# A change to a kernel

A Trainium2 kernel in raw Bass. Each change is traced through the code before it is run; then its result is given, and at the end why.

## The inputs

From the reference program:

~~~python
D_MODEL = 1024
BATCH = 1
SEQ = 256
DEPTH = 2
D_MIX = D_MODEL
MLA_HEADS = 8
NOPE_DIM = 64
ROPE_DIM = 32
V_DIM = 64
QK_DIM = NOPE_DIM + ROPE_DIM
Q_RANK = 256
KV_RANK = 128
MLA_WIDTH = MLA_HEADS * V_DIM
LRU_WIDTH = D_MIX - MLA_WIDTH
LRU_BLOCKS = 8
LRU_BLOCK = LRU_WIDTH // LRU_BLOCKS
CONV_WIDTH = 4
LRU_C = 8.0
IN_SPLITS = (Q_RANK, Q_RANK + KV_RANK, Q_RANK + KV_RANK + ROPE_DIM,
             Q_RANK + KV_RANK + ROPE_DIM + LRU_WIDTH)
IN_COLS = Q_RANK + KV_RANK + ROPE_DIM + 2 * LRU_WIDTH
D_FF = 2816
N_EXPERTS = 8
TOP_K = 2
D_FF_EXPERT = 3584
N_DENSE = (DEPTH + 1) // 2
N_MOE = DEPTH // 2
ROPE_THETA = 10000.0
Q_BLOCK = 128
EPS = 1e-6
kernel_name = "hymba_mla_rglru_moe_adaln_trunk"
~~~

The reference program's inputs, by name, type and shape:

~~~text
x: float32 [1, 256, 1024]
c: float32 [1, 1024]
positions: int32 [1, 256]
w_ada: float32 [2, 2, 1024, 3072]
b_ada: float32 [2, 2, 3072]
norm_gain: float32 [2, 2, 1024]
w_in: float32 [2, 1024, 1440]
latent_gain: float32 [2, 384]
w_q_up: float32 [2, 256, 768]
w_kv_up: float32 [2, 128, 1024]
q_gain: float32 [2, 96]
k_gain: float32 [2, 96]
conv_w: float32 [2, 4, 512]
conv_b: float32 [2, 512]
w_a: float32 [2, 8, 64, 64]
b_a: float32 [2, 512]
w_x: float32 [2, 8, 64, 64]
b_x: float32 [2, 512]
lru_lambda: float32 [2, 512]
out_gain: float32 [2, 1024]
w_out: float32 [2, 1024, 1024]
ffn_w_gate: float32 [1, 1024, 2816]
ffn_w_up: float32 [1, 1024, 2816]
ffn_w_down: float32 [1, 2816, 1024]
router_w: float32 [1, 1024, 8]
moe_w_gate: float32 [1, 8, 1024, 3584]
moe_w_up: float32 [1, 8, 1024, 3584]
moe_w_down: float32 [1, 8, 3584, 1024]
~~~

## The kernel

This version passes the check below. Parts that the changes do not touch are left out, as marked.

~~~python
from contextlib import ExitStack
import numpy as np
import concourse.bass as bass
from concourse import mybir
from concourse.alu_op_type import AluOpType as ALU
F32 = mybir.dt.float32
F32R = mybir.dt.float32r
I32 = mybir.dt.int32
U32 = mybir.dt.uint32
ACT = mybir.ActivationFunctionType
AX = mybir.AxisListType.X
P = 128
# ... lines 13 to 16 left out
FT = 2
EFT = 4
SLOTS = 7
SPLITS = 3
# ... lines 21 to 25 left out
def trunk(nc, x_in, c_in, pos_in, w_ada, b_ada, norm_gain, w_in, latent_gain, w_q_up, w_kv_up, q_gain, k_gain,
          conv_w, conv_b, w_a, b_a, w_x, b_x, lru_lambda, out_gain, w_out, ffn_gate, ffn_up, ffn_down,
          router_w, moe_gate, moe_up, moe_down, out):
    _, SEQ, D = x_in.shape
    DEPTH = w_ada.shape[0]
    IN_COLS = w_in.shape[2]
# ... lines 32 to 35 left out
    QK = q_gain.shape[1]
# ... lines 37 to 39 left out
    H = w_q_up.shape[2] // QK
    V = w_kv_up.shape[2] // H - NOPE
    D_FF = ffn_gate.shape[2]
# ... lines 43 to 46 left out
    KD = D // P
    LT = LRU // P
    FW = FT * P
    CHUNKS = D_FF // FW
    EW = EFT * P
    ECHUNKS = D_FFE // EW
    SCALE = float(QK) ** -0.5
    assert NT == 2 and KD == 8 and LT == 4 and H == 8 and V == 64 and D_FF % FW == 0 and D_FFE % EW == 0
    assert DEPTH == 2 and Q_RANK == 256 and KV_RANK == 128
    inv_freq = [float(np.float32(1e4) ** np.float32(-2 * i / ROPE)) for i in range(HALF)]
# ... lines 57 to 62 stand in the diff
                sems[name] = ctx.enter_context(nc.semaphore(name))
            return sems[name]
        ps = ctx.enter_context(nc.psum_tensor("ps", [P, 8, 512], F32))
        PIECE = KD * EW
        HALFP = PIECE // 2
        arena = sb("arena", SLOTS * PIECE)
        CELL = 3 * D
        CELLS = SLOTS * PIECE // CELL
# ... lines 71 to 78 stand in the diff
        iota = sb("iota", SEQ)
        colA = sb("colA", 126)
        colB = sb("colB", 96)
        adav = sb("adav", 4 * 24)[:, :].rearrange("p (a n) -> p a n", a=4)
        adaA = sb("adaA", 4 * KD)[:, :].rearrange("p (a n) -> p a n", a=4)
        cact = sb("cact", KD)
        hb = sb("hb", 16)
        m2ls = sb("m2ls", 2 * LT)
        st = sb("st", 48)
        rs = sb("rs", 48)
        mx = sb("mx", 2 * H)
        den = sb("den", 2 * H)
        mark = sb("mark", 16)
# ... lines 92 to 103 stand in the diff
            if len(dims) == 1:
                return v
            names = "abcd"[:len(dims)]
            return v.rearrange(f"p ({' '.join(names)}) -> p {' '.join(names)}",
                               **{k: d for k, d in zip(names[1:], dims[1:])})
        xn = part(F, 0, NT, D)
        gr = part(F, 0, LT, SEQ)
        cT = part(F, 1024, 3, SEQ)
        xp = part(F, 1792, LT, SEQ + TAPS - 1)
        mask = part(F, 2828, SEQ)
        gains = part(F, 3084, 4, QK)
        cs = part(F, 3468, NT, 2, HALF)
        rw = part(F, 3532, KD, NE)
# ... lines 117 to 137 left out
        rope_tmp = part(work, 17728, 4, H, HALF)
        qT = hT
# ... lines 140 to 147 stand in the diff
        sel = part(F, 3072, NT, P)
        swT = part(F, 3328, NT * P)
        ynat = hT[:, 0:KD // 2, :].rearrange("p k n -> p (k n)")
        gate_cols = ynat.rearrange("p (k n) -> p k n", k=KD)
        gate_row = hT[:, KD // 2:KD, :].rearrange("p k n -> p (k n)")
        pos_i = sb("pos_i", NT, I32)
        pos_f = sb("pos_f", NT)
        ivf = part(work, 2 * P, HALF)
# ... lines 156 to 197 stand in the diff
        pieces.append(("d", ECHUNKS - 1))
        NP = len(pieces)
# ... lines 200 to 228 stand in the diff
        def bank2(b, n=2):
            return ps[:, b:b + n, :].rearrange("p b n -> p (b n)")
        up_done = {c: 2 * pieces.index(("u", c)) + 1 for c in range(ECHUNKS)}
        turn_after = {up_done[c] + 2: c for c in range(ECHUNKS)}
        silu_after = {j: c for c, j in up_done.items()}
# ... lines 234 to 239 stand in the diff
                at = piece_slot(i) * PIECE
                es = bass.ds(e, 1)
                if kind == "d":
                    src = moe_down[0, es, c * EW:(c + 1) * EW, :].rearrange("e (f p) n -> p (e f) n", p=P)
                    dst = part(arena, at, EFT, D)
                else:
                    w = moe_gate if kind == "g" else moe_up
                    src = w[0, es, :, c * EW:(c + 1) * EW].rearrange("e (k p) f -> p (e k) f", p=P)
                    dst = part(arena, at, KD, EW)
                sp.dma_start(dst, src).then_inc(sem(f"piece{piece_slot(i)}_in"), 16)
            for kind, a, i, cell, waits in fills:
                for name, value in waits:
                    sp.wait_ge(sem(name), value)
# ... lines 253 to 272 stand in the diff
                        pair = w[a].rearrange("(i two) r c -> two r i c", two=2)
# ... lines 274 to 285 stand in the diff
                    piece(i, e)
            rest(0, 0, SLOTS, NP)
            sp.wait_ge(sem("meta"), 1)
            passes = sp.value_load(meta[0:1, 4 * NE:4 * NE + 1], min_val=NE, max_val=2 * NE)
            with sp.Fori(1, passes) as p:
                e = sp.value_load(meta[0:1, bass.ds(p, 1)], min_val=0, max_val=NE - 1)
                rest(p, e, 0, NP)
            sp.wait_ge(sem("x_final"), 1)
            sp.dma_start(out[0].rearrange("(t p) d -> p t d", p=P), x[:, :, :]).then_inc(sem("out"), 16)
            sp.wait_ge(sem("out"), 16)
        @block.gpsimd
        def _(pool):
            g = nc.gpsimd
            g.memset(ident[:, :], 0.0).then_inc(sem("g0"), 1)
            g.memset(ones[:, :], 1.0).then_inc(sem("g0"), 1)
# ... lines 301 to 303 left out
            for i, f in enumerate(inv_freq):
# ... lines 305 to 311 left out
                            pattern=[[-1, P]], channel_multiplier=1).then_inc(sem("consts"), 1)
            g.iota(iota[:, :], pattern=[[1, SEQ]], base=0, channel_multiplier=0,
# ... lines 314 to 321 stand in the diff
                    else:
                        g.tensor_scalar(w, w, cact[:, k:k + 1], 0.0, ALU.mult, ALU.add).then_inc(sem("g_prod"), 1)
                        pool.wait_ge(sem("g_prod"), n - a + 1)
                        g.tensor_tensor(w, w, prev, ALU.add).then_inc(sem("ada_step1"), 1)
                    pool.wait_ge(sem("ada_step1"), n + 1)
# ... lines 327 to 347 stand in the diff
            tr = nc.tensor.transpose
            def ada_reduce(a):
                if a == 0:
# ... lines 351 to 360 stand in the diff
                for j in range(KD):
# ... lines 362 to 365 left out
            def h_ready(n):
                pe.wait_ge(sem("hT_act"), n + 1)
                pe.wait_ge(sem("hT_dve"), n + 1)
            def residual_transposes(n):
                pe.wait_ge(sem("yg"), n + 1)
# ... lines 371 to 373 left out
                                  ident[:, :])
# ... lines 375 to 383 stand in the diff
                    for k in range(KD):
                        last = mm(ps[:, 4 + t, 0:LAT], hT[:, k, t * P:(t + 1) * P], win(k, 0, LAT),
                                  start=(k == 0), stop=(k == KD - 1))
                    last.then_inc(sem("lat_ps"), 1)
                for part_, b0 in ((0, 6), (1, 0)):
                    for i in range(LT):
                        c0 = LAT + part_ * LRU + i * P
                        for k in range(KD):
                            last = mm(ps[:, b0 + i // 2, (i % 2) * SEQ:(i % 2 + 1) * SEQ], win(k, c0, c0 + P),
                                      hT[:, k, :], start=(k == 0), stop=(k == KD - 1))
                    last.then_inc(sem("rec_ps"), 1)
                last = mm(ps[:, 3, 0:1], ident[:, :], zero[:, 0:1], start=True, stop=True)
                last.then_inc(sem("z_done"), 1)
# ... lines 397 to 403 left out
                wait_fill(pe, "small", l, 0)
# ... lines 405 to 434 left out
                last.then_inc(sem("rg_ps"), 1)
# ... lines 436 to 458 left out
                for h in range(H):
                    last = mm(ps[:, 6, h * V:(h + 1) * V], PT[:, 0, h, :], v_sb[:, 0, h * V:(h + 1) * V],
# ... lines 461 to 463 left out
                for i in range(LT):
                    last = mm(ps[:, 2, 0:SEQ], ones[:, :], la[:, i, :], start=(i == 0), stop=(i == LT - 1))
                last.then_inc(sem("rss_ps"), 1)
                pe.wait_ge(sem("on"), l + 1)
                for i in range(LT):
                    for t in range(NT):
                        last = tr(ps[:, i // 2, (i % 2) * SEQ + t * P:(i % 2) * SEQ + (t + 1) * P],
# ... lines 471 to 477 stand in the diff
                                  parts[k // 3][:, k % 3, j * P:(j + 1) * P], mT[:, k, :],
# ... lines 479 to 515 stand in the diff
                for t in range(NT):
                    for k in range(KD):
                        last = mm(ps[:, 4, t * NE:(t + 1) * NE], hT[:, k, t * P:(t + 1) * P], rw[:, k, :],
                                  start=(k == 0), stop=(k == KD - 1))
                last.then_inc(sem("lg_ps"), 1)
                for t in range(NT):
                    for j in range(KD):
                        last = tr(ps[:, 2 * t + j // 4, (j % 4) * P:(j % 4 + 1) * P], hT[:, j, t * P:(t + 1) * P],
# ... lines 524 to 526 left out
                mm(ps[:, 5, 0:NE], tri, rs[:, 0:NE], start=True, stop=True)
                mm(ps[:, 5, NE:2 * NE], ones[:, :], rs[:, 0:NE], start=True, stop=False)
                mm(ps[:, 5, NE:2 * NE], tri, rs[:, NE:2 * NE], start=False, stop=True)
                mm(ps[:, 6, 0:NE], ones[:, :], rs[:, 0:NE], start=True, stop=False)
                mm(ps[:, 6, 0:NE], ones[:, :], rs[:, NE:2 * NE], start=False, stop=True).then_inc(sem("rank_ps"), 1)
# ... lines 532 to 545 left out
            def one_pass(p):
# ... lines 547 to 560 left out
                def triple(out_, xh, xl, at, n, first, last_):
                    b, c0 = at
                    h, lo = wh[:, b, c0:c0 + n], wl[:, b, c0:c0 + n]
                    mm(out_, xh, h, start=first, stop=False, skip_group_check=True)
                    mm(out_, xh, lo, start=False, stop=False, skip_group_check=True)
                    return mm(out_, xl, h, start=False, stop=last_, skip_group_check=True)
                for j in range(HP):
                    kind, c = pieces[j // 2]
# ... lines 569 to 601 left out
            pe.wait_ge(sem("rowsA_in"), 16 * 9)
# ... lines 603 to 613 left out
        def _(act):
            A = nc.scalar.activation
            r = rowsA
            s = sem("rowsA_in")
            act.dma_start(r[C0:C0 + 8, :], c_in[0].rearrange("(j p) -> j p", p=P)).then_inc(s, 16)
            act.dma_start(r[NG:NG + 32, :], norm_gain.rearrange("l s (j p) -> (l s j) p", p=P)).then_inc(s, 16)
# ... lines 620 to 623 left out
            for at, v in ((CB, conv_b), (BA, b_a), (BX, b_x), (LM, lru_lambda)):
                act.dma_start(r[at:at + 8, :], v.rearrange("l (j p) -> (l j) p", p=P)).then_inc(s, 16)
            act.dma_start(pos_i[:, :], pos_in[0].rearrange("(t p) -> p t", p=P),
# ... lines 627 to 634 stand in the diff
            A(m2ls[:, :], colA[:, LM:LM + 8], ACT.Abs).then_inc(sem("a_set"), 1)
            act.wait_ge(sem("a_set"), 2)
            A(m2ls[:, :], m2ls[:, :], ACT.Exp, scale=-1.0).then_inc(sem("a_set"), 1)
            act.wait_ge(sem("ang"), 1)
            A(cs.rearrange("p t i n -> p i t n"), ang, ACT.Sin).then_inc(sem("cs"), 1)
            roots = [0]
            def root(n):
# ... lines 642 to 648 stand in the diff
                    act.wait_ge(sem("x_new"), n)
# ... lines 650 to 655 stand in the diff
                    last = A(hT[:, j, :], ps[:, j // 2, (j % 2) * SEQ:(j % 2 + 1) * SEQ], ACT.Identity,
                             bias=adav[:, n, j:j + 1], scale=adaA[:, n, j:j + 1])
                last.then_inc(sem("hT_act"), 1)
            def gate_evac(n):
# ... lines 660 to 666 stand in the diff
                    act.wait_ge(sem("lat_ps"), 2 * l + t + 1)
                    for i, (a, b) in enumerate(((0, Q_RANK), (Q_RANK, Q_RANK + KV_RANK), (Q_RANK + KV_RANK, LAT))):
                        last = A(cn[:, t, a:b], ps[:, 4 + t, a:b], ACT.Square, accum_out=st[:, 3 * t + i:3 * t + i + 1])
# ... lines 670 to 673 left out
                A(xp[:, :, TAPS - 1:], bank2(6).rearrange("p (i n) -> p i n", i=LT), ACT.Copy).then_inc(sem("xp"), 1)
                act.wait_ge(sem("rec_ps"), 2 * l + 2)
                A(gr, bank2(0).rearrange("p (i n) -> p i n", i=LT), ACT.Copy).then_inc(sem("rec_sb"), 1)
                act.wait_ge(sem("rec_sb"), l + 1)
                A(lq, gr, ACT.Square).then_inc(sem("g_sq"), 1)
# ... lines 679 to 699 left out
                A(lq, lq, ACT.Tanh, scale=GELU_B).then_inc(sem("g_tanh"), 1)
# ... lines 701 to 706 left out
                act.wait_ge(sem("rg_ps"), l + 1)
# ... lines 708 to 717 left out
                for n, (buf, keys) in enumerate(((s1, SEQ), (s0, P))):
                    act.wait_ge(sem("nmax"), 2 * l + n + 1)
                    for h in range(H):
                        last = A(buf[:, h, :], buf[:, h, :], ACT.Exp, bias=mx[:, n * H + h:n * H + h + 1],
                                 scale=SCALE, accum_out=den[:, n * H + h:n * H + h + 1])
                    last.then_inc(sem("p"), 1)
                act.wait_ge(sem("pT_ps"), 2 * l + 1)
                A(PT[:, 1, :, :].rearrange("p h n -> p (h n)"), bank2(2), ACT.Copy).then_inc(sem("pT_a"), 1)
                act.wait_ge(sem("pT_ps"), 2 * l + 2)
                A(PT[:, 0, :, :].rearrange("p h n -> p (h n)"), bank2(0), ACT.Copy).then_inc(sem("pT_a"), 1)
                act.wait_ge(sem("lq_free"), l + 1)
                A(lq, la, ACT.Sqrt).then_inc(sem("lroot"), 1)
                act.wait_ge(sem("rec"), l + 1)
                A(la, lx, ACT.Square).then_inc(sem("recsq"), 1)
                act.wait_ge(sem("o_sb"), l + 1)
                for t in range(NT):
                    last = A(PT[:, t, 0:H // 2, :].rearrange("p h n -> p (h n)"),
# ... lines 735 to 739 left out
                A(rbc, rbc, ACT.Sqrt).then_inc(sem("rbc_root"), 1)
                act.wait_ge(sem("onT_ps"), l + 1)
                for i in range(2):
                    last = A(mT[:, i, :], ps[:, 0, i * SEQ:(i + 1) * SEQ], ACT.Copy,
                             scale=colA[:, OG + 8 * l + i:OG + 8 * l + i + 1])
                last.then_inc(sem("mT_a"), 1)
# ... lines 746 to 759 stand in the diff
                act.wait_ge(sem("hnat_ps"), 1)
                A(hnat[:, 0, :], bank2(0), ACT.Copy).then_inc(sem("hnat"), 1)
                act.wait_ge(sem("w_dif"), 1)
                A(st[:, 8:10], st[:, 8:10], ACT.Exp).then_inc(sem("w_exp"), 1)
# ... lines 764 to 767 left out
            def one_pass(p):
                def high(j):
                    i = j // 2
                    act.wait_ge(sem(f"piece{piece_slot(i)}_in"), 16 * (NP // SLOTS * p + i // SLOTS + 1))
                    act.wait_ge(sem("w_used"), p * HP + j + 1)
                    A(wh[:, j % SPLITS, :], piece_half(j), ACT.Copy).then_inc(sem("w_hi"), 1)
# ... lines 774 to 780 left out
                A(swT, ps[:, 6, 0:NT * P], ACT.Copy).then_inc(sem("swT"), 1)
                high(2)
                for j in range(HP):
                    if j in silu_after:
                        c = silu_after[j]
                        act.wait_ge(sem("w_used"), p * HP + j + 1 + SPLITS)
                        A(e_tg, ps[:, 2 * (c % 2), :], ACT.Tanh, scale=0.5).then_inc(sem("e_tanh"), 1)
# ... lines 788 to 800 left out
        def _(dve):
            v = nc.vector
            chain = [0]
            def link(ins):
                chain[0] += 1
                ins.then_inc(sem("dve"), 1)
                dve.wait_ge(sem("dve"), chain[0])
# ... lines 808 to 814 left out
            v.tensor_copy(colA[:, :], ps[:, 0, 0:126])
            v.tensor_copy(colB[:, :], ps[:, 0, P:P + 96]).then_inc(sem("cols_in"), 1)
            dve.wait_ge(sem("cols_in"), 1)
            link(v.tensor_scalar(hb[:, :], colA[:, BA:BA + 16], 0.5, None, ALU.mult))
            dve.wait_ge(sem("a_set"), 3)
            link(v.tensor_scalar(cact[:, :], cact[:, :], 0.5, 0.5, ALU.mult, ALU.add))
            link(v.tensor_tensor(cact[:, :], cact[:, :], colA[:, C0:C0 + KD], ALU.mult))
# ... lines 822 to 829 stand in the diff
                    last = v.scalar_tensor_tensor(out=w, in0=w, scalar=cact[:, i:i + 1], in1=prev, op0=ALU.mult,
                                                  op1=ALU.add)
                last.then_inc(sem("ada_step0"), 1)
                dve.wait_ge(sem("ada_step0"), i + 1)
# ... lines 834 to 866 left out
                    v.tensor_copy(mark[:, 5:6], cact[:, 0:1]).then_inc(sem("ang"), 1)
# ... lines 868 to 874 stand in the diff
                    dve.wait_ge(sem("x_in"), 16)
# ... lines 876 to 886 stand in the diff
                    last = v.tensor_scalar(hT[:, j, :], ps[:, j // 2, (j % 2) * SEQ:(j % 2 + 1) * SEQ],
                                           adaA[:, n, j:j + 1], adav[:, n, j:j + 1], ALU.mult, ALU.add)
                last.then_inc(sem("hT_dve"), 1)
            def residual(n):
                for j in range(KD // 2, KD):
                    last = v.tensor_scalar(ygT[:, j, :], ps[:, 4 + j // 2, (j % 2) * SEQ:(j % 2 + 1) * SEQ],
                                           adav[:, n, 16 + j:17 + j], None, ALU.mult)
                link(last)
                dve.wait_ge(sem("yg_a"), n + 1)
                v.tensor_copy(mark[:, 7:8], cact[:, 0:1]).then_inc(sem("yg"), 1)
# ... lines 897 to 914 left out
            def mixer(l):
# ... lines 916 to 931 left out
                if l == 0:
                    dve.wait_ge(sem("gains_in"), 64)
# ... lines 934 to 944 left out
                for w in range(TAPS):
                    for i in range(LT):
                        col = colA[:, CW + 16 * l + 4 * w + i:CW + 16 * l + 4 * w + i + 1]
                        src = xp[:, i, w:w + SEQ]
# ... lines 949 to 958 left out
                for t, (bq, bk) in enumerate(((4, 2), (6, 0))):
# ... lines 960 to 963 left out
                    v.tensor_reduce(st[:, H:2 * H], sqq[:, :, NOPE:QK], AX, ALU.add).then_inc(sem("sq_used"), 1)
# ... lines 965 to 971 left out
                    for half in range(2):
                        hs = slice(4 * half, 4 * half + 4)
# ... lines 974 to 1040 left out
                for i in range(LT):
                    v.scalar_tensor_tensor(out=mT[:, LT + i, :], in0=lx[:, i, :],
                                           scalar=colA[:, OG + 8 * l + LT + i:OG + 8 * l + LT + i + 1], in1=rbc,
                                           op0=ALU.mult, op1=ALU.mult)
                dve.wait_ge(sem("onT_ps"), l + 1)
                for i in range(2, LT):
                    last = v.tensor_scalar(mT[:, i, :], ps[:, 1, (i - 2) * SEQ:(i - 1) * SEQ],
                                           colA[:, OG + 8 * l + i:OG + 8 * l + i + 1], None, ALU.mult)
                link(last)
                dve.wait_ge(sem("mT_a"), l + 1)
                v.tensor_copy(mark[:, 9:10], cact[:, 0:1]).then_inc(sem("mT"), 1)
# ... lines 1052 to 1067 stand in the diff
                dve.wait_ge(sem("lg_ps"), 1)
                lg = st[:, 16:32]
                link(v.tensor_copy(lg, ps[:, 4, 0:NT * NE]))
                for t in range(NT):
                    top = part(F, 2560 + 64 * t, 8)
                    idx = part(F, 2568 + 64 * t, 8).bitcast(U32)
                    idf = part(F, 2576 + 64 * t, 8)
                    one = part(F, 2584 + 64 * t, 2, 8)
# ... lines 1076 to 1140 left out
            def one_pass(p, e, second):
                def low(j):
                    dve.wait_ge(sem("w_hi"), p * HP + j + 1)
                    v.tensor_tensor(wl[:, j % SPLITS, :], piece_half(j), wh[:, j % SPLITS, :].bitcast(F32),
                                    ALU.subtract).then_inc(sem("w_lo"), 1)
# ... lines 1146 to 1151 left out
                for half in range(2):
                    dve.wait_ge(sem("hT_hi"), 2 * p + half + 1)
                    v.tensor_tensor(hTl[:, half * 4:half * 4 + 4, :].rearrange("p k n -> p (k n)"), ps[:, half, :],
                                    hTh[:, half * 4:half * 4 + 4, :].rearrange("p k n -> p (k n)").bitcast(F32),
                                    ALU.subtract).then_inc(sem("hT_lo"), 1)
# ... lines 1157 to 1180 left out
                dve.wait_ge(sem("w_used"), (p + 1) * HP + SPLITS)
# ... lines 1182 to 1197 left out
def kernel(**inputs):
# ... lines 1199 to 1202 left out
    for name in _INS:
        a = np.ascontiguousarray(inputs[name])
        arrays[f"in_{name}"] = a
        args.append(nc.dram_tensor(f"in_{name}", a.shape, mybir.dt.from_np(a.dtype), kind="ExternalInput").ap())
    shape = arrays["in_x"].shape
    args.append(nc.dram_tensor("out_x", shape, F32, kind="ExternalOutput").ap())
# ... lines 1209 to 1211 left out
~~~

## The check

Each version is built for the chip and then run in the instruction-level simulator with its race detector on. The run must end, and the outputs must be finite and agree with the reference within bounds. A version can fail by a data race, a semaphore race, a deadlock, NaN or inf, wrong values, a read of memory that it has not written, or a refusal by the build. The simulator fills memory that was never written with NaN and refuses most reads of bytes that still belong to an earlier tile.

## Change 1, to the kernel above

~~~diff
--- before.py
+++ after.py
@@ -57,6 +57,10 @@
     with ExitStack() as ctx:
         def sb(name, cols, dt=F32):
             return ctx.enter_context(nc.sbuf_tensor(name, [P, cols], dt))
+        def two_views(name, cols):
+            with nc.sbuf_tensor(f"{name}_r", [P, cols], F32R) as rounded:
+                pass
+            return sb(name, cols), rounded
         sems = {}
         def sem(name):
             if name not in sems:
@@ -71,8 +75,8 @@
         WORK0 = 3
         work = arena[:, WORK0 * CELL:CELLS * CELL]
         x = sb("x", NT * D)[:, :].rearrange("p (t d) -> p t d", t=NT)
-        hT = sb("hT", KD * SEQ)[:, :].rearrange("p (k n) -> p k n", k=KD)
-        F = sb("F", 3724)
+        hT, hTr = (v[:, :].rearrange("p (k n) -> p k n", k=KD) for v in two_views("hT", KD * SEQ))
+        F, Fr = two_views("F", 3724)
         ident = sb("ident", P)
         ones = sb("ones", P)
         zero = sb("zero", 2)
@@ -92,12 +96,10 @@
         posm = sb("posm", NT * NE)[:, :].rearrange("p (t e) -> p t e", t=NT)
         wts = sb("wts", NT * NE)[:, :].rearrange("p (t e) -> p t e", t=NT)
         meta = sb("meta", 2 * 2 * NE + 1, I32)
-        wh = sb("wh", SPLITS * HALFP, F32R)[:, :].rearrange("p (s n) -> p s n", s=SPLITS)
-        wl = sb("wl", SPLITS * HALFP, F32R)[:, :].rearrange("p (s n) -> p s n", s=SPLITS)
-        hTh = sb("hTh", KD * P, F32R)[:, :].rearrange("p (k n) -> p k n", k=KD)
-        hTl = sb("hTl", KD * P, F32R)[:, :].rearrange("p (k n) -> p k n", k=KD)
-        fTh = sb("fTh", EFT * P, F32R)[:, :].rearrange("p (k n) -> p k n", k=EFT)
-        fTl = sb("fTl", EFT * P, F32R)[:, :].rearrange("p (k n) -> p k n", k=EFT)
+        split, splitr = two_views("split", 2 * SPLITS * HALFP)
+        wh = splitr[:, 0:SPLITS * HALFP].rearrange("p (s n) -> p s n", s=SPLITS)
+        wl = splitr[:, SPLITS * HALFP:].rearrange("p (s n) -> p s n", s=SPLITS)
+        tokens, tokensr = two_views("tokens", 3 * D)
         def part(buf, at, *dims):
             n = int(np.prod(dims))
             v = buf[:, at:at + n]
@@ -140,8 +142,16 @@
         ygT = hT
         rowsA = part(work, 0, P)
         rowsB = part(work, P, P)
-        f_tg = part(F, 0, FT, SEQ)
-        f_hid = part(F, FT * SEQ, 2, FT, SEQ)
+        f_tg = part(F, 0, FT * SEQ)
+        f_hid = part(F, FT * SEQ, FT * SEQ)
+        hh = part(tokensr, 0, KD, SEQ)
+        hl = hTr
+        fh = part(tokensr, KD * SEQ, 2, FT * SEQ)
+        fl = part(Fr, 2 * FT * SEQ, 2, FT * SEQ)
+        hTh = part(tokensr, 0, KD, P)
+        hTl = part(tokensr, KD * P, KD, P)
+        fTh = part(tokensr, 2 * KD * P, EFT, P)
+        fTl = part(tokensr, (2 * KD + EFT) * P, EFT, P)
         hnat = part(F, 0, NT, D)
         e_tg = part(F, 2048, EW)
         e_hid = part(F, 2560, EW)
@@ -156,42 +166,45 @@
         ang = part(work, 3 * P, 2, NT, HALF)
         angk = part(work, 4 * P, 2, NT, HALF)
         C0, NG, OG, LG, CW, CB, BA, BX, LM = 0, 8, 40, 56, 62, 94, 102, 110, 118
-        def ada_fills(a, cells, step, *waits):
-            return [("ada", a, k, cells[k], waits[0].get(k, [])) for k in range(KD)]
-        fills = ada_fills(0, (0, 1, 2, 7, 8, 0, 1, 7), 0, {5: [("ada_step0", 2)], 6: [("ada_step0", 3)],
-                                                           7: [("ada_step0", 5)]}) + [
-            ("win", 0, 3, 6, []),
-            ("win", 0, 2, 2, []),
-            ("win", 0, 0, 0, [("ada_step0", 7)]),
-            ("win", 0, 1, 1, [("ada_step0", 8)]),
-            ("small", 0, 0, None, [("wbd_zero", 1)]),
+        SPLIT0, TOKENS = CELLS, CELLS + 2 * SPLITS * HALFP // CELL
+        def place(cell, cols):
+            if cell < CELLS:
+                return arena[:, cell * CELL:cell * CELL + cols]
+            if cell < TOKENS:
+                return split[:, (cell - SPLIT0) * CELL:(cell - SPLIT0) * CELL + cols]
+            return tokens[:, 0:cols]
+        units = [("g", 0), ("u", 0)]
+        for c in range(1, CHUNKS):
+            units += [("g", c), ("u", c), ("d", c - 1)]
+        units.append(("d", CHUNKS - 1))
+        fills = [("ada", 0, k, c, []) for k, c in enumerate((0, 1, 2, 4, 5, 6, 7, 8))]
+        fills += [("win", 0, i, SPLIT0 + i, []) for i in range(4)]
+        fills += [("small", 0, 0, None, [("wbd_zero", 1)])]
+        fills += [("ada", 1, k, c, w) for k, (c, w) in enumerate((
+            (TOKENS, []), (0, [("ada_step0", 2)]), (1, [("ada_step0", 3)]), (2, [("ada_step0", 4)]),
+            (TOKENS, [("ada_step1", 2)]), (0, [("ada_step1", 3)]), (9, [("z_done", 1)]), (12, [("z_done", 1)])))]
+        fills += [("wout", 0, 0, 1, [("ada_step1", 4)]), ("wout", 0, 1, 2, [("ada_step1", 5)]),
+                  ("wout", 0, 2, 0, [("ada_step1", 7)])]
+        ada2 = [("ada", 2, k, c, w) for k, (c, w) in enumerate((
+            (11, [("z_done", 1)]), (10, [("z_done", 1)]), (TOKENS, [("ada_step1", 6)]), (0, [("wout_done", 1)]),
+            (1, [("ada_red", 2)]), (2, [("wout_done", 1)]), (0, [("ada_step1", 13)]), (1, [("ada_step1", 14)])))]
+        ada3 = [("ada", 3, k, (2, 0)[k % 2], [("ada_step1", 15 + k if k < 2 else 16 + k)]) for k in range(KD)]
+        ffn = [("ffn", 0, c, WORK0 + 2 * (c % 3),
+                [("f_lo", units.index(("d", c - 3)) + 1) if c >= 3 else ("wout_done", 1)]) for c in range(CHUNKS)]
+        fills += ada2[:3] + [ffn[0], ada2[3], ffn[1], ada2[4], ada2[5], ffn[2], ada2[6], ada2[7]]
+        for c in range(3, CHUNKS):
+            fills += [ffn[c], ada3[c - 3]]
+        assert CHUNKS - 3 == KD
+        fills += [
+            ("win", 1, 0, 2, [("ada_step1", 24)]),
+            ("win", 1, 1, 6, [("f_lo", 3 * CHUNKS)]),
+            ("win", 1, 2, 1, [("ada_red", 3)]),
+            ("win", 1, 3, 0, [("ada_red", 4)]),
+            ("small", 1, 0, None, [("wbd_zero", 2)]),
+            ("wout", 1, 0, 9, [("f_wused", 3 * CHUNKS)]),
+            ("wout", 1, 1, 10, []),
+            ("wout", 1, 2, 11, []),
         ]
-        def mixer_fills(l):
-            step = 16 * l
-            a = 2 * l + 1
-            return ada_fills(a, (0, 1) * 4, 0, {k: [("z_done", l + 1)] if k == 0 else
-                                                [("ada_step1", step + k)] if k > 1 else [] for k in range(KD)}) + [
-                ("wout", l, 0, 2, []),
-                ("wout", l, 1, 0, [("ada_step1", step + 8)]),
-                ("wout", l, 2, 3, [("rg_ps", l + 1)]),
-            ]
-        fills += mixer_fills(0)
-        ffn_cells = (2, 4, 6, 0)
-        for c in range(CHUNKS):
-            fills.append(("ffn", 0, c, ffn_cells[c % 4],
-                          [("wout_done", 1)] if c == 0 else [("ada_red", 2)] if c == 3 else
-                          [("f_used", c - 3)] if c > 3 else []))
-        assert CHUNKS == 11
-        fills += ada_fills(2, (0, 1, 8, 0, 1, 0, 1, 8), 0, {0: [("f_used", 8)], 3: [("ada_step1", 10)],
-                                                            4: [("ada_step1", 11)], 5: [("ada_step1", 13)],
-                                                            6: [("ada_step1", 14)], 7: [("ada_step1", 12)]}) + [
-            ("win", 1, 0, 0, [("ada_step1", 15)]),
-            ("win", 1, 1, 1, [("ada_step1", 16)]),
-            ("win", 1, 2, 2, [("f_used", 9)]),
-            ("win", 1, 3, 6, [("f_used", 11)]),
-            ("small", 1, 0, None, [("wbd_zero", 2)]),
-        ]
-        fills += mixer_fills(1)
         pieces = [("g", 0), ("u", 0)]
         for c in range(1, ECHUNKS):
             pieces += [("g", c), ("u", c), ("d", c - 1)]
@@ -200,29 +213,24 @@
         HP = 2 * NP
         assert NP % SLOTS == 0 and HP % SPLITS == 0
         for i in range(SLOTS):
-            fills.append(("moe", 0, i, None, [("wout_done", 2)] if i == 0 else [("ada_red", 4)] if i == 5 else []))
-        n_dma = {"ada": 1, "win": 1, "wout": 1, "ffn": 3, "small": 6}
+            fills.append(("moe", 0, i, None, {0: [("z_done", 2)], 2: [("rg_ps", 2)], 3: [("wout_done", 2)]}.get(i, [])))
+        n_dma = {"ada": 1, "win": 1, "wout": 1, "small": 6}
         landed, total = {}, {}
         for kind, a, i, cell, _ in fills:
-            if kind != "moe":
-                key = (kind, cell)
-                total[key] = total.get(key, 0) + 16 * n_dma[kind]
-                landed[kind, a, i] = (key, total[key])
-        def fill_sem(key):
-            kind, cell = key
-            return sem(f"{kind}{'' if cell is None else cell}_in")
+            if kind in n_dma:
+                total[cell] = total.get(cell, 0) + 16 * n_dma[kind]
+                landed[kind, a, i] = (cell, total[cell])
+        def fill_sem(cell):
+            return sem("small_in" if cell is None else f"place{cell}_in")
         def wait_fill(eng, kind, a, i):
-            key, value = landed[kind, a, i]
-            eng.wait_ge(fill_sem(key), value)
-            return key[1] * CELL if key[1] is not None else None
-        def chunk_parts(c):
-            at = landed["ffn", 0, c][0][1] * CELL
-            g = part(arena, at, KD, FW)
-            u = part(arena, at + KD * FW, KD, FW)
-            d = part(arena, at + 2 * KD * FW, FT, D)
-            return g, u, d
+            cell, value = landed[kind, a, i]
+            eng.wait_ge(fill_sem(cell), value)
+            return cell
+        def unit(kind, c):
+            at = (WORK0 + 2 * (c % 3)) * CELL + "gud".index(kind) * HALFP
+            return arena[:, at:at + HALFP]
         def piece_slot(i):
-            return (i + 2) % SLOTS
+            return i % SLOTS
         def piece_half(j):
             at = piece_slot(j // 2) * PIECE + (j % 2) * HALFP
             return arena[:, at:at + HALFP]
@@ -234,6 +242,7 @@
         block = ctx.enter_context(nc.Block())
         @block.sync
         def _(sp):
+            sp.wait_ge(sem("rowsA_in"), 16 * 9)
             sp.dma_start(x[:, :, :], x_in[0].rearrange("(t p) d -> p t d", p=P)).then_inc(sem("x_in"), 16)
             def piece(i, e):
                 kind, c = pieces[i]
@@ -253,20 +262,26 @@
                 if kind == "moe":
                     piece(i, 0)
                     continue
-                s = fill_sem((kind, cell))
-                at = None if cell is None else cell * CELL
+                if kind == "ffn":
+                    f = slice(i * FW, (i + 1) * FW)
+                    for u, src, dims in (("g", ffn_gate[0][:, f].rearrange("(k p) f -> p k f", p=P), (KD, FW)),
+                                         ("u", ffn_up[0][:, f].rearrange("(k p) f -> p k f", p=P), (KD, FW)),
+                                         ("d", ffn_down[0][f, :].rearrange("(f p) n -> p f n", p=P), (FT, D))):
+                        sp.dma_start(part(unit(u, i), 0, *dims), src).then_inc(sem(f"ffn_{u}{i % 3}_in"), 16)
+                    continue
+                s = fill_sem(cell)
                 if kind == "ada":
-                    sp.dma_start(arena[:, at:at + 3 * D], w_ada[a // 2, a % 2, i * P:(i + 1) * P, :]).then_inc(s, 16)
+                    sp.dma_start(place(cell, 3 * D), w_ada[a // 2, a % 2, i * P:(i + 1) * P, :]).then_inc(s, 16)
                 elif kind == "win":
-                    sp.dma_start(part(arena, at, 2, IN_COLS),
+                    sp.dma_start(part(place(cell, 2 * IN_COLS), 0, 2, IN_COLS),
                                  w_in[a, i * 2 * P:(i + 1) * 2 * P, :].rearrange("(k p) n -> p k n", p=P))\
                         .then_inc(s, 16)
                 elif kind == "wout":
                     n = min(3, KD - 3 * i)
-                    sp.dma_start(part(arena, at, n, D),
+                    sp.dma_start(part(place(cell, n * D), 0, n, D),
                                  w_out[a, i * 3 * P:(i * 3 + n) * P, :].rearrange("(k p) n -> p k n", p=P))\
                         .then_inc(s, 16)
-                elif kind == "small":
+                else:
                     sp.dma_start(wq, w_q_up[a].rearrange("(k p) n -> p k n", p=P)).then_inc(s, 16)
                     sp.dma_start(wkv, w_kv_up[a]).then_inc(s, 16)
                     for g, w in enumerate((w_a, w_x)):
@@ -274,12 +289,6 @@
                         for two in range(2):
                             r = slice(64 * two, 64 * two + 64)
                             sp.dma_start(wbd[r, g, :, r], pair[two]).then_inc(s, 16)
-                else:
-                    g, u, d = chunk_parts(i)
-                    f = slice(i * FW, (i + 1) * FW)
-                    sp.dma_start(g, ffn_gate[0][:, f].rearrange("(k p) f -> p k f", p=P)).then_inc(s, 16)
-                    sp.dma_start(u, ffn_up[0][:, f].rearrange("(k p) f -> p k f", p=P)).then_inc(s, 16)
-                    sp.dma_start(d, ffn_down[0][f, :].rearrange("(f p) n -> p f n", p=P)).then_inc(s, 16)
             def rest(p, e, n0, n1):
                 for i in range(n0, n1):
                     sp.wait_ge(sem("w_lo"), p * HP + 2 * (i - SLOTS) + 2)
@@ -314,8 +323,7 @@
                    allow_small_or_imprecise_dtypes=True).then_inc(sem("consts"), 1)
             def ada(a):
                 for k in range(KD):
-                    at = wait_fill(pool, "ada", a, k)
-                    w = arena[:, at:at + 3 * D]
+                    w = place(wait_fill(pool, "ada", a, k), 3 * D)
                     n = (a - 1) * KD + k
                     if k == 0:
                         g.tensor_scalar(w, w, cact[:, 0:1], 0.0, ALU.mult, ALU.add).then_inc(sem("ada_step1"), 1)
@@ -327,21 +335,22 @@
                     prev = w
             for l in range(DEPTH):
                 if l:
-                    pool.wait_ge(sem("f_used"), CHUNKS)
+                    pool.wait_ge(sem("f_lo"), 3 * CHUNKS)
                     pool.wait_ge(sem("xT_ps"), 3)
                 else:
                     pool.wait_ge(sem("cols_in"), 1)
                     pool.wait_ge(sem("xT_ps"), 1)
                     pool.wait_ge(sem("setup"), 2)
+                    pool.wait_ge(sem("ada_step0"), 5)
                 g.memset(wbd[:, 0, :, :], 0.0).then_inc(sem("g2"), 1)
                 g.memset(wbd[:, 1, :, :], 0.0).then_inc(sem("g2"), 1)
                 g.memset(xp[:, :, 0:TAPS - 1], 0.0).then_inc(sem("pad"), 1)
                 pool.wait_ge(sem("g2"), 2 * (l + 1))
                 pool.wait_ge(sem("pad"), l + 1)
                 g.memset(mark[:, 0:1], 0.0).then_inc(sem("wbd_zero"), 1)
-                ada(2 * l + 1)
                 if l == 0:
-                    ada(2)
+                    for a in (1, 2, 3):
+                        ada(a)
         @block.tensor
         def _(pe):
             mm = nc.tensor.matmul
@@ -351,10 +360,9 @@
                     pe.wait_ge(sem("ada_step0"), KD)
                 else:
                     pe.wait_ge(sem("ada_step1"), KD * a)
-                at = landed["ada", a, KD - 1][0][1] * CELL
-                acc = arena[:, at:at + 3 * D]
+                acc = place(landed["ada", a, KD - 1][0], 3 * D)
                 for j in range(3 * KD):
-                    last = mm(ps[:, 4, j:j + 1], acc[:, j * P:(j + 1) * P], ones[:, 0:1], start=True, stop=True)
+                    last = mm(ps[:, 4 + (a == 3), j:j + 96], acc[:, j * P:(j + 1) * P], ones[:, 0:96], start=True, stop=True)
                 last.then_inc(sem("ada_red"), 1)
             def norm_transposes(n):
                 pe.wait_ge(sem("xn"), n + 1)
@@ -375,9 +383,10 @@
                 last.then_inc(sem("res_ps"), 1)
             def mixer(l):
                 norm_transposes(2 * l)
-                ada_reduce(2 * l)
+                if l == 0:
+                    ada_reduce(0)
                 h_ready(2 * l)
-                parts = [part(arena, wait_fill(pe, "win", l, i), 2, IN_COLS) for i in range(4)]
+                parts = [part(place(wait_fill(pe, "win", l, i), 2 * IN_COLS), 0, 2, IN_COLS) for i in range(4)]
                 def win(k, a, b):
                     return parts[k // 2][:, k % 2, a:b]
                 for t in range(NT):
@@ -471,7 +480,7 @@
                                   osb[:, t, 2 * i:2 * i + 2, :].rearrange("p a b -> p (a b)"), ident[:, :])
                 last.then_inc(sem("onT_ps"), 1)
                 pe.wait_ge(sem("mT"), l + 1)
-                parts = [part(arena, wait_fill(pe, "wout", l, i), 3, D) for i in range(3)]
+                parts = [part(place(wait_fill(pe, "wout", l, i), 3 * D), 0, 3, D) for i in range(3)]
                 for j in range(KD):
                     for k in range(KD):
                         last = mm(ps[:, 4 + j // 2, (j % 2) * SEQ:(j % 2 + 1) * SEQ],
@@ -479,37 +488,43 @@
                                   start=(k == 0), stop=(k == KD - 1))
                 last.then_inc(sem("wout_done"), 1)
                 residual_transposes(2 * l)
+                if l == 0:
+                    pe.wait_ge(sem("yg"), 1)
+                    ada_reduce(1)
             def dense():
                 norm_transposes(1)
-                ada_reduce(1)
-                h_ready(1)
-                def down(c):
-                    _, _, wd = chunk_parts(c)
-                    pe.wait_ge(sem("f_hid"), c + 1)
+                def triple(out_, w, xh, xl, first, last_):
+                    h, lo = (s[:, w[0], w[1]:w[1] + P] for s in (wh, wl))
+                    mm(out_, h, xh, start=first, stop=False, skip_group_check=True)
+                    mm(out_, h, xl, start=False, stop=False, skip_group_check=True)
+                    return mm(out_, lo, xh, start=False, stop=last_, skip_group_check=True)
+                for n, (kind, c) in enumerate(units):
+                    pe.wait_ge(sem("f_lo"), n + 1)
+                    if kind == "d":
+                        pe.wait_ge(sem("fl"), c + 1)
+                        for f in range(FT):
+                            fs = slice(f * SEQ, (f + 1) * SEQ)
+                            for j in range(KD):
+                                last = triple(ps[:, 4 + j // 2, (j % 2) * SEQ:(j % 2 + 1) * SEQ],
+                                              (n % SPLITS, f * D + j * P), fh[:, c % 2, fs], fl[:, c % 2, fs],
+                                              c == 0 and f == 0 and j % 2 == 0, c == CHUNKS - 1 and f == FT - 1)
+                        last.then_inc(sem("f_wused"), 1)
+                        continue
+                    if kind == "g" and c >= 2:
+                        pe.wait_ge(sem("f_hid"), c - 1)
                     for f in range(FT):
-                        for j in range(KD):
-                            last = mm(ps[:, 4 + j // 2, (j % 2) * SEQ:(j % 2 + 1) * SEQ], wd[:, f, j * P:(j + 1) * P],
-                                      f_hid[:, c % 2, f, :], start=(c == 0 and f == 0 and j % 2 == 0),
-                                      stop=(c == CHUNKS - 1 and f == FT - 1), skip_group_check=True)
-                    last.then_inc(sem("f_used"), 1)
-                for c in range(CHUNKS):
-                    wait_fill(pe, "ffn", 0, c)
-                    wg, wu, _ = chunk_parts(c)
-                    if c >= 2:
-                        pe.wait_ge(sem("f_hid"), c - 1)
-                    for w, b in ((wg, 0), (wu, 1)):
-                        for f in range(FT):
-                            for k in range(KD):
-                                last = mm(ps[:, 2 * (c % 2) + b, f * SEQ:(f + 1) * SEQ], w[:, k, f * P:(f + 1) * P],
-                                          hT[:, k, :], start=(k == 0), stop=(k == KD - 1))
-                    last.then_inc(sem("f_gu"), 1)
-                    if c:
-                        down(c - 1)
-                down(CHUNKS - 1)
+                        for k in range(KD):
+                            if n == 0 and f == 0 and k % 4 == 0:
+                                pe.wait_ge(sem("hl"), k // 4 + 1)
+                            last = triple(ps[:, 2 * (c % 2) + (kind == "u"), f * SEQ:(f + 1) * SEQ],
+                                          (n % SPLITS, k * FW + f * P), hh[:, k, :], hl[:, k, :], k == 0, k == KD - 1)
+                    last.then_inc(sem("f_wused"), 1)
                 residual_transposes(1)
+                pe.wait_ge(sem("yg"), 2)
+                ada_reduce(2)
+                ada_reduce(3)
             def experts():
                 norm_transposes(3)
-                ada_reduce(3)
                 h_ready(3)
                 pe.wait_ge(sem("consts"), 4)
                 pe.wait_ge(sem("rw_in"), 16)
@@ -627,8 +642,8 @@
                           allow_slow_non_contiguous=True).then_inc(sem("pos_in"), 16)
             for l in range(DEPTH):
                 for i, v in enumerate((q_gain, k_gain)):
-                    act.dma_start(gains[:, 2 * l + i, :], v[l:l + 1, :].partition_broadcast(P)
-                                  if False else v[l:l + 1, :].broadcast_to([P, QK])).then_inc(sem("gains_in"), 16)
+                    act.dma_start(gains[:, 2 * l + i, :], v[l:l + 1, :].broadcast_to([P, QK]))\
+                        .then_inc(sem("gains_in"), 16)
             act.dma_start(rw, router_w[0].rearrange("(k p) e -> p k e", p=P)).then_inc(sem("rw_in"), 16)
             act.wait_ge(sem("cols_in"), 1)
             A(cact[:, :], colA[:, C0:C0 + KD], ACT.Tanh, scale=0.5).then_inc(sem("a_set"), 1)
@@ -642,7 +657,7 @@
                 roots[0] += 1
                 act.wait_ge(sem("ms"), roots[0])
                 A(rs[:, 0:n], st[:, 0:n], ACT.Sqrt).then_inc(sem("root"), 1)
-            def norm(n):
+            def norm(n, meanwhile=None):
                 if n == 0:
                     act.wait_ge(sem("x_in"), 16)
                 else:
@@ -650,6 +665,8 @@
                 for t in range(NT):
                     A(xn[:, t, :], x[:, t, :], ACT.Square, accum_out=st[:, t:t + 1]).then_inc(sem("ss_n"), 1)
                 root(NT)
+                if meanwhile:
+                    meanwhile()
                 act.wait_ge(sem("xT_ps"), n + 1)
                 act.wait_ge(sem("mod"), n + 1)
                 for j in range(KD // 2):
@@ -660,7 +677,7 @@
                 for j in range(KD // 2):
                     last = A(ygT[:, j, :], ps[:, 4 + j // 2, (j % 2) * SEQ:(j % 2 + 1) * SEQ], ACT.Copy,
                              scale=adav[:, n, 16 + j:17 + j])
-                last.then_inc(sem("yg"), 1) if False else last.then_inc(sem("yg_a"), 1)
+                last.then_inc(sem("yg_a"), 1)
             def mixer(l):
                 norm(2 * l)
                 for t in range(NT):
@@ -746,14 +763,29 @@
                 act.wait_ge(sem("wout_done"), l + 1)
                 gate_evac(2 * l)
             def dense():
-                norm(1)
-                for c in range(CHUNKS):
-                    act.wait_ge(sem("f_gu"), c + 1)
-                    if c:
-                        act.wait_ge(sem("f_hid"), c)
-                    A(f_tg.rearrange("p f n -> p (f n)"), ps[:, 2 * (c % 2), :], ACT.Tanh, scale=0.5)\
-                        .then_inc(sem("f_tanh"), 1)
-                act.wait_ge(sem("f_used"), CHUNKS)
+                def high(n):
+                    kind, c = units[n]
+                    act.wait_ge(sem(f"ffn_{kind}{c % 3}_in"), 16 * (c // 3 + 1))
+                    if n >= SPLITS:
+                        act.wait_ge(sem("f_wused"), n - SPLITS + 1)
+                    else:
+                        act.wait_ge(sem("ada_step1"), 11)
+                    A(wh[:, n % SPLITS, :], unit(kind, c), ACT.Copy).then_inc(sem("f_hi"), 1)
+                norm(1, lambda: [high(n) for n in range(SPLITS)])
+                act.wait_ge(sem("ada_step1"), 12)
+                for half, ready in enumerate(("hT_act", "hT_dve")):
+                    act.wait_ge(sem(ready), 2)
+                    A(hh[:, 4 * half:4 * half + 4, :], hT[:, 4 * half:4 * half + 4, :], ACT.Copy)\
+                        .then_inc(sem("hh"), 1)
+                for n, (kind, c) in enumerate(units):
+                    if kind == "u":
+                        act.wait_ge(sem("f_wused"), n + 1)
+                        A(f_tg, ps[:, 2 * (c % 2), :], ACT.Tanh, scale=0.5).then_inc(sem("f_tanh"), 1)
+                        act.wait_ge(sem("f_hid"), c + 1)
+                        A(fh[:, c % 2, :], f_hid, ACT.Copy).then_inc(sem("fh"), 1)
+                    if n + SPLITS < len(units):
+                        high(n + SPLITS)
+                act.wait_ge(sem("f_wused"), len(units))
                 gate_evac(1)
             def experts():
                 norm(3)
@@ -822,8 +854,7 @@
             v.tensor_copy(mark[:, 4:5], cact[:, 0:1]).then_inc(sem("setup"), 1)
             prev = None
             for i in range(KD):
-                at = wait_fill(dve, "ada", 0, i)
-                w = arena[:, at:at + 3 * D]
+                w = place(wait_fill(dve, "ada", 0, i), 3 * D)
                 if prev is None:
                     last = v.tensor_scalar(w, w, cact[:, 0:1], None, ALU.mult)
                 else:
@@ -868,7 +899,7 @@
                 if i == 2:
                     dve.wait_ge(sem("cs"), 1)
                     v.tensor_copy(mark[:, 6:7], cact[:, 0:1]).then_inc(sem("setup"), 1)
-            def norm(n):
+            def norm(n, meanwhile=None):
                 dve.wait_ge(sem("ss_n"), 2 * (n + 1))
                 rstd(NT, 1.0 / D)
                 if n == 0:
@@ -876,11 +907,14 @@
                 for t in range(NT):
                     last = v.tensor_scalar(xn[:, t, :], x[:, t, :], rs[:, t:t + 1], None, ALU.mult)
                 last.then_inc(sem("xn"), 1)
-                dve.wait_ge(sem("ada_red"), n + 1)
-                link(v.tensor_tensor(adav[:, n, :], ps[:, 4, 0:24], colB[:, 24 * n:24 * n + 24], ALU.add))
-                v.scalar_tensor_tensor(out=adaA[:, n, :], in0=adav[:, n, 8:16], scalar=1.0,
-                                       in1=colA[:, NG + 8 * n:NG + 8 * n + 8], op0=ALU.add, op1=ALU.mult)\
-                    .then_inc(sem("mod"), 1)
+                for a in ((0,), (1,), (2, 3), ())[n]:
+                    dve.wait_ge(sem("ada_red"), a + 1)
+                    link(v.tensor_tensor(adav[:, a, :], ps[:, 4 + (a == 3), 0:24], colB[:, 24 * a:24 * a + 24], ALU.add))
+                    v.scalar_tensor_tensor(out=adaA[:, a, :], in0=adav[:, a, 8:16], scalar=1.0,
+                                           in1=colA[:, NG + 8 * a:NG + 8 * a + 8], op0=ALU.add, op1=ALU.mult)\
+                        .then_inc(sem("mod"), 1)
+                if meanwhile:
+                    meanwhile()
                 dve.wait_ge(sem("xT_ps"), n + 1)
                 dve.wait_ge(sem("mod"), n + 1)
                 for j in range(KD // 2, KD):
@@ -1052,16 +1086,33 @@
                 dve.wait_ge(sem("wout_done"), l + 1)
                 residual(2 * l)
             def dense():
-                norm(1)
-                for c in range(CHUNKS):
-                    dve.wait_ge(sem("f_tanh"), c + 1)
-                    b = 2 * (c % 2)
-                    tg = f_tg.rearrange("p f n -> p (f n)")
-                    link(v.scalar_tensor_tensor(out=tg, in0=tg, scalar=1.0, in1=ps[:, b, :], op0=ALU.add, op1=ALU.mult))
-                    v.scalar_tensor_tensor(out=f_hid[:, c % 2, :, :].rearrange("p f n -> p (f n)"), in0=tg,
-                                           scalar=0.5, in1=ps[:, b + 1, :], op0=ALU.mult, op1=ALU.mult)\
-                        .then_inc(sem("f_hid"), 1)
-                dve.wait_ge(sem("f_used"), CHUNKS)
+                def low(n):
+                    dve.wait_ge(sem("f_hi"), n + 1)
+                    v.tensor_tensor(wl[:, n % SPLITS, :], unit(*units[n]), wh[:, n % SPLITS, :].bitcast(F32),
+                                    ALU.subtract).then_inc(sem("f_lo"), 1)
+                norm(1, lambda: low(0))
+                dve.wait_ge(sem("hT_dve"), 2)
+                for half in range(2):
+                    hs = slice(4 * half, 4 * half + 4)
+                    dve.wait_ge(sem("hh"), half + 1)
+                    v.tensor_tensor(hl[:, hs, :], hT[:, hs, :], hh[:, hs, :].bitcast(F32), ALU.subtract)\
+                        .then_inc(sem("hl"), 1)
+                low(1)
+                low(2)
+                for n, (kind, c) in enumerate(units):
+                    if kind == "u":
+                        dve.wait_ge(sem("f_tanh"), c + 1)
+                        b = 2 * (c % 2)
+                        link(v.scalar_tensor_tensor(out=f_tg, in0=f_tg, scalar=1.0, in1=ps[:, b, :], op0=ALU.add,
+                                                    op1=ALU.mult))
+                        v.scalar_tensor_tensor(out=f_hid, in0=f_tg, scalar=0.5, in1=ps[:, b + 1, :], op0=ALU.mult,
+                                               op1=ALU.mult).then_inc(sem("f_hid"), 1)
+                        dve.wait_ge(sem("fh"), c + 1)
+                        v.tensor_tensor(fl[:, c % 2, :], f_hid, fh[:, c % 2, :].bitcast(F32), ALU.subtract)\
+                            .then_inc(sem("fl"), 1)
+                    if n + SPLITS < len(units):
+                        low(n + SPLITS)
+                dve.wait_ge(sem("f_wused"), len(units))
                 residual(1)
             def experts():
                 norm(3)
~~~

### Trace

1. Hunks in order.
 - `two_views` makes an F32R name beside an F32 one, for `hT`, `F`, `split` and `tokens`. `split` replaces `wh`/`wl`; `tokens` replaces `hTh`..`fTl`.
 - Dense views: `f_tg`, `f_hid`, `hh`, `hl`, `fh`, `fl`.
 - `place`, `units` and `fills` are rebuilt with new cells and waits; semaphores become `place{cell}_in` and `ffn_{kind}{c % 3}_in`; `piece_slot` changes.
 - SP gains a `rowsA_in` wait. Pool runs ada 1, 2 and 3 in the first layer.
 - PE: 96-column `ada_reduce`, with a=3 in bank 5, at moved places; the dense FFN uses three split products.
 - ScalarE and VectorE gain `high`, `low`, `meanwhile`, `hh` and `hl`.

2. Sizes. HALFP is 2048, so `split` has 12288 columns, the old `wh` plus `wl`. `tokens` has 3072, the old 1024+1024+512+512. There is no growth. CELL is 3072 and CELLS is 9, so SPLIT0 is 9 and TOKENS is 13. A win cell needs 2880 columns and fits. A dense chunk is 3*2048 = 6144 columns, two cells: 3-4, 5-6 or 7-8. The aliasing relies on the freed `_r` range being handed to the next equal-sized allocation; the allocator is not printed, and nothing printed contradicts it.

3. Do 96-column writes spoil the sums? Matmul j writes columns j..j+95 and matmul j+1 starts one later, so column j is last written by matmul j, for 0..23. The last one ends at column 118. VectorE reads 0:24. Values hold.

4. Is bank 4 free when `ada_reduce(1)` runs? `yg` >= 1 follows ScalarE's evacuation of banks 4-5 (`yg_a`) and VectorE's linked evacuation of 6-7. The destination of `residual_transposes` is in lines left out. For a=2 and a=3 the banks are 4 and 5, so VectorE reading bank 4 after `ada_red` 3 does not meet the a=3 write. Mixer 1 writes 4+t only after `h_ready(2)`, behind both linked reads. The Trainium skill's PSUM page guards by bank and quadrant, and these waits do that.

5. `mod` counts: n=0 gives 1, n=1 gives 2, n=2 gives 3 and 4, n=3 none. Readers wait for n+1, so `mod` 3 means a=2 and `mod` 4 means a=3. Counts agree.

6. Fills for a=1. Cell 0 waits `ada_step0` 2 (step 1 reads w0 as `prev`), cell 1 waits 3, cell 2 waits 4. TOKENS again waits `ada_step1` 2, cell 0 waits 3. Cells 9 and 12 wait `z_done`, so the win readers are done. `wout` goes to cell 1 after 4, cell 2 after 5, cell 0 after 7: each is one past the step that read the old tile as `prev`. Pool's `g_prod` target n-a+1 = 7(a-1)+k still counts right. Reuse closes.

7. Fills for a=2: TOKENS waits 6 (k=4 of a=1, read at n=5). Cells 0, 1, 2 follow `wout_done` or `ada_red` 2. k=6 waits 13 (n=11's tile, read at 12), k=7 waits 14. For a=3: k=0 waits 15, k=1 waits 16, middle k=4 waits 20 (k=2 is n=18, read at 19), k=7 waits 23. The final accumulators are cell 1 (a=2) and cell 0 (a=3); wins 2 and 3 wait `ada_red` 3 and 4 there. Win 0 in cell 2 waits 24. No overlap is found.

8. Does `split` get overwritten early? `high(0..2)` writes cells 9-10 after `ada_step1` 11; cell 10 (k=1 of a=2) is last read at n=10, and cell 9 at n=7. `low` writes cells 11-12: cell 11 was read at n=9, and cell 12 is the a=1 accumulator, released by VectorE's own `ada_red` 2 wait. `hh` writes `tokens` after `ada_step1` 12, past n=11's read of k=2. Closed by those two ScalarE waits and VectorE's `ada_red` 2 wait.

9. Dense loop, first trips. Units are g0,u0,g1,u1,d0,g2,... PE g0 waits `f_lo` 1, then `hl` 1 and 2, which follow `hh` and both hT evacuations, so the removed `h_ready(1)` is covered. u0 raises `f_wused` 2; tanh, `f_hid` 1, `fh` 1, `fl` 1 follow. `high(3)` waits `f_wused` 1, `high(4)` waits 2; `low(4)` gives `f_lo` 5, and d0 waits for that and `fl` 1. No wait points forward.

10. Middle and end. g3 is loaded by ffn[3] after `f_lo` 5, when d0 of the same cells has been read by both engines. SP reaches it after `ada_step1` 13 and 14, which depend on Pool and earlier fills only. g5 waits `f_hid` 4, releasing bank pair 2-3 from chunk 3. u10 is unit 30, d9 31, d10 32: total 33, matching `3 * CHUNKS`. `fh` slot c%2 is rewritten after u(c), which PE issues after d(c-2); the PE page states that matmuls complete in program order. `f_hid` is rewritten only after `fh`.

11. Accumulation: gate/up groups start at k=0 and run one after another. In `down`, `start` falls on even j of c=0, f=0, first product only; odd j finds cleared bits and overwrites, as the skill describes. Later products add. Dropping low*low is small. `hl` over `hT` is elementwise at equal addresses, and `fl` sits in F 1024..2047, free once `xT_ps` 2 has passed.

12. Layer 1. Pool's pad write overlaps `fl` and `xn`; `xT_ps` 3 follows all dense matmuls. `wout` 1 in cells 9-11 waits `f_wused` 33. Expert slots 0-1 cover cells 0, 1 and part of 2, freed by `z_done` 2. Slot 2 adds work columns 0..3071 after `rg_ps` 2; the earlier `wout` used only 0..2047 there under that wait, and the occupants of 2048..3071 are in lines left out. Likewise Pool's `ada_step0` 5 frees cells through 4 before `wbd` and `small`, whose offsets are unseen. Nothing printed shows a clash.

13. Weighing: no printed fault survives. The riskiest new access is `split` being written over live ada tiles; `act.wait_ge(sem("ada_step1"), 11)` with the `ada_red` wait closes it. The remaining risk is unseen layout of `work`, the residual transposes' banks and the two-view allocation. The version is expected to pass.

Verdict before the run: it passes the check (chance of passing: 75 in 100).

### Result

The version passed the check.

## Why change 1 passed

A near version failed with a data race:

~~~text
RaceCondition: Single-core race (core 0)
WRITE(split_r) without proper synchronization with prior op READ(split) which is PE instruction #338, but this WRITE is only synchronized with PE instructions through #337.
Prior Instruction I-937 :  PE Matmult wait:S[ada_step1]>=8 out=[dt.float32@ps_set+2048:[[4096, 128], [1, 96]]] in=[dt.float32@ones_set:[[128, 128], [1, 96]], dt.float32@split_set+3072:[[12288, 128], [1, 128]]] start_tensor_calc=True stop_tensor_calc=True tile_size=(128, 128) tile_position=(0, 0) 
[cut]
~~~

From that version to this one:

~~~diff
--- before.py
+++ after.py
@@ -183,9 +183,9 @@
         fills += [("ada", 1, k, c, w) for k, (c, w) in enumerate((
             (TOKENS, []), (0, [("ada_step0", 2)]), (1, [("ada_step0", 3)]), (2, [("ada_step0", 4)]),
-            (TOKENS, [("ada_step1", 2)]), (0, [("ada_step1", 3)]), (9, [("z_done", 1)]), (10, [("z_done", 1)])))]
+            (TOKENS, [("ada_step1", 2)]), (0, [("ada_step1", 3)]), (9, [("z_done", 1)]), (12, [("z_done", 1)])))]
         fills += [("wout", 0, 0, 1, [("ada_step1", 4)]), ("wout", 0, 1, 2, [("ada_step1", 5)]),
                   ("wout", 0, 2, 0, [("ada_step1", 7)])]
         ada2 = [("ada", 2, k, c, w) for k, (c, w) in enumerate((
-            (11, [("z_done", 1)]), (12, [("z_done", 1)]), (TOKENS, [("ada_step1", 6)]), (0, [("wout_done", 1)]),
+            (11, [("z_done", 1)]), (10, [("z_done", 1)]), (TOKENS, [("ada_step1", 6)]), (0, [("wout_done", 1)]),
             (1, [("ada_red", 2)]), (2, [("wout_done", 1)]), (0, [("ada_step1", 13)]), (1, [("ada_step1", 14)])))]
         ada3 = [("ada", 3, k, (2, 0)[k % 2], [("ada_step1", 15 + k if k < 2 else 16 + k)]) for k in range(KD)]
@@ -363,6 +363,5 @@
                 acc = place(landed["ada", a, KD - 1][0], 3 * D)
                 for j in range(3 * KD):
-                    at = (a == 3) * P * 2 + j
-                    last = mm(ps[:, 4, at:at + 96], acc[:, j * P:(j + 1) * P], ones[:, 0:96], start=True, stop=True)
+                    last = mm(ps[:, 4 + (a == 3), j:j + 96], acc[:, j * P:(j + 1) * P], ones[:, 0:96], start=True, stop=True)
                 last.then_inc(sem("ada_red"), 1)
             def norm_transposes(n):
@@ -911,6 +910,5 @@
                 for a in ((0,), (1,), (2, 3), ())[n]:
                     dve.wait_ge(sem("ada_red"), a + 1)
-                    at = (a == 3) * 2 * P
-                    link(v.tensor_tensor(adav[:, a, :], ps[:, 4, at:at + 24], colB[:, 24 * a:24 * a + 24], ALU.add))
+                    link(v.tensor_tensor(adav[:, a, :], ps[:, 4 + (a == 3), 0:24], colB[:, 24 * a:24 * a + 24], ALU.add))
                     v.scalar_tensor_tensor(out=adaA[:, a, :], in0=adav[:, a, 8:16], scalar=1.0,
                                            in1=colA[:, NG + 8 * a:NG + 8 * a + 8], op0=ALU.add, op1=ALU.mult)\
~~~

The tightest place is the a=1 accumulator, the last ada tile that PE reads while ScalarE may already be filling `split`. `high(0..2)` writes `wh`, columns 0..6143, which are cells 9 and 10, after the waits for its own loads and `act.wait_ge(sem("ada_step1"), 11)`. That count shows Pool has finished n=0..10. It says nothing of PE's `ada_reduce(1)`, which itself needs only `ada_step1` 8, and nothing ScalarE has waited on before that point in `norm(1)` follows `ada_red` 2.

The near version put the accumulator in cell 10. The message's PE read at `split_set+3072`, waiting `S[ada_step1]>=8`, is the j=0 matmul of that reduction. The racing `WRITE(split_r)` is likely `high`; the message does not name its instruction.

The passing version has `(12, [("z_done", 1)])` for k=7. Cell 12 is columns 9216..12287, inside `wl`, which only VectorE's `low` writes, and `norm(1)` there passes `dve.wait_ge(sem("ada_red"), a + 1)` with a=1 before `meanwhile()` runs `low(0)`. Cell 10 now holds k=1 of a=2, n=9, last read at n=10, which `ada_step1` 11 covers.

The rule is in the code and the message: a wait on Pool's count does not order a write behind a PE read that Pool's counted steps do not themselves follow.

On a chip. No chip run of this version is shown, and a pass in the simulator leaves that open.

The trace in hindsight. The forecast was right. Step 8 decided it: it gives cell 12 as "the a=1 accumulator, released by VectorE's own `ada_red` 2 wait", and matches cells 9 and 10 to `ada_step1` 11. Those are the two conditions the near version broke for cell 10.



Step 2 rested on a guess about how the allocator reuses the freed `_r` range. Step 4 left the destination of `residual_transposes` unseen, and step 12 left the `work` offsets and the occupants of columns 2048..3071 unseen. The pass settles these doubts for the simulator only.

To carry over. When a buffer is reused under a second name, check for each tile in it that the new writer's wait covers that tile's last reader, including a PE reduction that reads the final accumulator after the Pool steps whose count the writer waits on.
